# A change to a kernel

A Trainium2 kernel in Tile. Each change is traced through the code before it is run; then its result is given, and at the end why.

## The inputs

From the reference program:

~~~python
D_MODEL = 2048
BATCH = 1
SEQ = 512
DEPTH = 1
CHUNK = 64
QUERY_BLOCK = 128
D_MIX = D_MODEL
SB_WIDTH = D_MIX // 2
SB_HEADS = 8
SB_HEAD_DIM = SB_WIDTH // SB_HEADS
GLA_VALUE_WIDTH = D_MIX - SB_WIDTH
GLA_HEADS = 4
GLA_KEY_WIDTH = GLA_VALUE_WIDTH // 2
GLA_HEAD_K = GLA_KEY_WIDTH // GLA_HEADS
GLA_HEAD_V = GLA_VALUE_WIDTH // GLA_HEADS
GLA_GATE_RANK = 16
GLA_GATE_TAU = 16.0
NORM_EPS = 1e-6
SPLIT_SIZES = (SB_WIDTH, SB_WIDTH, SB_WIDTH, SB_WIDTH,
               GLA_KEY_WIDTH, GLA_KEY_WIDTH, GLA_VALUE_WIDTH,
               GLA_VALUE_WIDTH, GLA_GATE_RANK)
IN_WIDTH = sum(SPLIT_SIZES)
kernel_name = "hybrid_stickbreaking_gla_block"
_drawn_inputs = setup_inputs
def setup_inputs(seed: int = 0) -> dict:
    key = jax.random.key(seed)
    ks = jax.random.split(key, 11)
    f32 = jnp.float32
    x = jax.random.normal(ks[0], (BATCH, SEQ, D_MODEL), f32)
    norm_gain = 1.0 + 0.02 * jax.random.normal(ks[1], (DEPTH, D_MODEL), f32)
    w_in = jax.random.normal(ks[2], (DEPTH, D_MODEL, IN_WIDTH), f32) * D_MODEL ** -0.5
    sb_q_gain = 1.0 + 0.02 * jax.random.normal(ks[3], (DEPTH, SB_HEAD_DIM), f32)
    sb_k_gain = 1.0 + 0.02 * jax.random.normal(ks[4], (DEPTH, SB_HEAD_DIM), f32)
    sb_o_gain = 1.0 + 0.02 * jax.random.normal(ks[5], (DEPTH, SB_WIDTH), f32)
    gla_w_alpha = jax.random.normal(ks[6], (DEPTH, GLA_GATE_RANK, GLA_KEY_WIDTH), f32) * GLA_GATE_RANK ** -0.5
    gla_b_alpha = 0.1 * jax.random.normal(ks[7], (DEPTH, GLA_KEY_WIDTH), f32)
    gla_o_gain = 1.0 + 0.02 * jax.random.normal(ks[8], (DEPTH, GLA_VALUE_WIDTH), f32)
    w_out = jax.random.normal(ks[9], (DEPTH, D_MIX, D_MODEL), f32) * (0.5 * D_MIX ** -0.5)
    return {"x": x, "norm_gain": norm_gain, "w_in": w_in, "sb_q_gain": sb_q_gain,
            "sb_k_gain": sb_k_gain, "sb_o_gain": sb_o_gain, "gla_w_alpha": gla_w_alpha,
            "gla_b_alpha": gla_b_alpha, "gla_o_gain": gla_o_gain, "w_out": w_out}
def setup_inputs(seed=0):
    import zlib
    import numpy as np
    out = dict(_drawn_inputs(seed))
    spreads = {}
    factors = {'norm_gain': 5.157,
     'sb_q_gain': 8.0,
     'sb_k_gain': 8.0,
     'sb_o_gain': 8.0,
     'gla_b_alpha': 6.373,
     'gla_o_gain': 8.0}
    for name, (base, spread) in spreads.items():
        noise = np.random.default_rng([zlib.crc32(name.encode()), seed]).standard_normal(out[name].shape)
        drawn = base * np.exp(spread * noise) if base else spread * noise
        out[name] = __import__('jax').numpy.asarray(drawn.astype(out[name].dtype))
    for name, factor in factors.items():
        out[name] = (out[name] * factor).astype(out[name].dtype)
    return out
~~~

## The kernel

This version passes the check below. Lines that stand in the diff are not repeated here, as marked.

~~~python
from contextlib import ExitStack
import concourse.bass as bass
import concourse.tile as tile
from concourse import mybir
from concourse._compat import with_exitstack
F32 = mybir.dt.float32
F32R = mybir.dt.float32r
AF = mybir.ActivationFunctionType
ALU = mybir.AluOpType
PSUM = bass.MemoryType.PSUM
P = 128
S = 512
D = 2048
NK = D // P
NB = S // P
KU = 2
NU = NK // KU
NG_IN = 14
NG_OUT = 4
SBH = 8
GH = 4
RANK = 16
EPS = 1e-6
# ... lines 24 to 35 stand in the diff
    work = ctx.enter_context(tc.tile_pool(name="work", bufs=1))
    small = ctx.enter_context(tc.tile_pool(name="small", bufs=1))
# ... lines 38 to 49 stand in the diff
        return small.tile([P, n], F32, name=name, tag=f"sm{n}", bufs=16)
    def urgent():
        return tc.high_priority(offset=URGENT)
    turn = [0]
    def evac(dst, src, scale=None):
        turn[0] ^= 1
        if turn[0]:
            if scale is None:
                nc.scalar.copy(dst, src)
            else:
                nc.scalar.activation(dst, src, AF.Copy, scale=scale)
        elif scale is None:
            nc.vector.tensor_copy(dst, src)
        else:
            nc.vector.tensor_scalar(dst, src, scale, None, ALU.mult)
    def blocked(ap, n=NB):
        return ap.rearrange("p (b c) -> p b c", b=n)
    def spread(ap, n, c):
        return ap.rearrange("p (b o) -> p b o", o=1).broadcast_to([P, n, c])
    def weight_unit(src, tag):
        with urgent():
            st = wpool.tile([P, KU, S], F32, name=f"st_{tag}", tag="st", bufs=2)
            nc.sync.dma_start(st, src)
            hi = wpool.tile([P, KU, S], F32R, name=f"hi_{tag}", tag="hi", bufs=3)
            nc.scalar.copy(hi, st)
# ... lines 75 to 83 stand in the diff
                    k = u * KU + i
                    js = slice(j * P, (j + 1) * P)
                    first, last = k == 0, k == NK - 1
                    if tmajor:
                        terms = [(a_hi[k][:, js], hi[:, i, :]), (a_hi[k][:, js], lo[:, i, :]),
                                 (a_lo[k][:, js], hi[:, i, :])]
                    else:
# ... lines 91 to 124 stand in the diff
        nc.scalar.activation(y, y, AF.Exp, scale=-0.5)
        t = sm(f"t_{tag}", n)
        nc.vector.tensor_tensor(t, y, y, ALU.mult)
        nc.vector.scalar_tensor_tensor(t, t, -0.5, v, ALU.mult, ALU.mult)
        r = sm(f"r_{tag}", n)
        nc.vector.scalar_tensor_tensor(r, t, 1.5, y, ALU.add, ALU.mult)
        return r
    def rstd_of(ss, n, d, tag):
# ... lines 133 to 252 stand in the diff
                nc.vector.tensor_scalar(t, kvs[b], gm[h][:, b:b + 1], None, ALU.mult)
            else:
# ... lines 255 to 260 stand in the diff
            o = ptile(f"o{h}_{half}")
            for c in range(2):
# ... lines 263 to 271 stand in the diff
                b = half * 2 + c
# ... lines 273 to 299 stand in the diff
            with urgent():
                evac(t, acc[j])
            for h in range(4):
                junk = work.tile([P, P], F32, name=f"jq_{tag}{j}{h}", tag="junkq", bufs=1)
                nc.scalar.activation(junk, t[:, h * P:(h + 1) * P], AF.Square,
                                     accum_out=ss[:, j * 4 + h:j * 4 + h + 1])
            ns.append(t)
        v = sm(f"v_{tag}", 16)
        nc.vector.tensor_tensor(blocked(v), blocked(ss), spread(rstd2, NB, 4), ALU.mult)
        nc.vector.tensor_scalar(v, v, EPS, None, ALU.add)
        r = rsqrt(v, 16, tag)
# ... lines 311 to 325 stand in the diff
        nc.vector.tensor_tensor(lo, t, hi.bitcast(F32), ALU.subtract)
        return hi, lo, t
# ... lines 328 to 340 stand in the diff
        nc.scalar.activation(e, e, AF.Ln, bias=1.0)
        sp = e
        nc.vector.scalar_tensor_tensor(sp, ps, 0.0, e, ALU.max, ALU.add)
        for d in diag:
            ds = slice(d * P, (d + 1) * P)
            nc.gpsimd.affine_select(out=sp[:, ds], in_=sp[:, ds], compare_op=ALU.is_gt, fill=0.0,
                                    base=0, pattern=[[-1, P]], channel_multiplier=1)
        cs = wk(f"cs_{tag}")
        nc.vector.tensor_tensor_scan(cs[:, ::-1], rst[:, ::-1], sp[:, ::-1], 0.0, ALU.mult, ALU.add)
        nc.vector.tensor_tensor(cs, ps, cs, ALU.subtract)
        for d in diag:
            ds = slice(d * P, (d + 1) * P)
# ... lines 353 to 373 stand in the diff
            junk = work.tile([P, P], F32, name=f"ja{h}{tb}", tag="junkq", bufs=1)
# ... lines 375 to 413 stand in the diff
        for j in range(4):
            et = e0 + j
            z = wk(f"gz{et}")
            with urgent():
                nc.vector.tensor_tensor(z, acc[j], rbc, ALU.mult)
            e = wk(f"ge{et}")
            nc.scalar.activation(e, z, AF.Abs)
            nc.scalar.activation(e, e, AF.Exp, scale=-1.0)
            nc.scalar.activation(e, e, AF.Ln, bias=1.0)
# ... lines 423 to 434 stand in the diff
        cs = slice(g * S, (g + 1) * S)
# ... lines 436 to 442 stand in the diff
def _tiled(w, order=None):
    import numpy as np
    n = w.shape[1] // S
    t = w.reshape(NK, P, n, S)
    if order is not None:
        t = t[order]
    t = t.reshape(NU, KU, P, n, S).transpose(3, 0, 2, 1, 4)
    return np.ascontiguousarray(t)
def kernel(x, norm_gain, w_in, sb_q_gain, sb_k_gain, sb_o_gain, gla_w_alpha,
           gla_b_alpha, gla_o_gain, w_out):
    import numpy as np
    import concourse.bacc as bacc
    from concourse.bass_utils import run_bass_kernel_spmd
    a = np.asarray
    w = a(w_in)[0]
    rows = [a(norm_gain)[0].reshape(16, P), a(sb_q_gain)[0].reshape(1, P), a(sb_k_gain)[0].reshape(1, P),
            a(sb_o_gain)[0].reshape(8, P), a(gla_b_alpha)[0].reshape(4, P), a(gla_o_gain)[0].reshape(8, P)]
    arrays = {
        "x": np.ascontiguousarray(a(x)[0]),
        "xT": np.ascontiguousarray(a(x)[0].T),
        "w_in": _tiled(w[:, :NG_IN * S]),
        "w_lr": np.ascontiguousarray(w[:, NG_IN * S:].reshape(NK, P, RANK).transpose(1, 0, 2)),
        "w_alpha": np.ascontiguousarray(a(gla_w_alpha)[0]),
        "vecs": np.ascontiguousarray(np.concatenate(rows, 0).T),
        "w_out": _tiled(a(w_out)[0], list(range(8, 16)) + list(range(8))),
    }
    nc = bacc.Bacc("TRN2", target_bir_lowering=False, num_devices=1)
    args = [nc.dram_tensor(f"in_{k}", v.shape, mybir.dt.from_np(v.dtype), kind="ExternalInput").ap()
            for k, v in arrays.items()]
    o = nc.dram_tensor("out_0", (S, D), F32, kind="ExternalOutput").ap()
    with tile.TileContext(nc) as tc:
        body(tc, *args, o)
    r = run_bass_kernel_spmd(nc, [{f"in_{k}": v for k, v in arrays.items()}], core_ids=[0])
    return r.results[0]["out_0"].reshape(1, S, D)
~~~

## The check

Each version is built for the chip and then run in the instruction-level simulator with its race detector on. The run must end, and the outputs must be finite and agree with the reference within bounds. A version can fail by a data race, a semaphore race, a deadlock, NaN or inf, wrong values, a read of memory that it has not written, or a refusal by the build. The simulator fills memory that was never written with NaN and refuses most reads of bytes that still belong to an earlier tile. Tile gives a tile its slot at its first write; tiles of one tag take their slots in the order in which the code first writes them, while other ready work may be reordered; a deadlock over slots is found when the kernel is built.

## Change 1, to the kernel above

~~~diff
--- before.py
+++ after.py
@@ -24,12 +24,40 @@
 INV_TAU = 1.0 / 16.0
 HD_SCALE = float(P) ** -0.5
 V_NG, V_GQ, V_GK, V_GO, V_BA, V_GGO, NV = 0, 16, 17, 18, 26, 30, 38
-NWK, NRING = 10, 26
+NWK, NWT, NRING = 8, 6, 26
 URGENT = 1500
+LAT_W = 12.0
+class Sides:
+    def __init__(self):
+        self.t = 0.0
+        self.chains = []
+    def spawn(self, gen):
+        c = [gen, None, self.t]
+        self.chains.append(c)
+        self.advance(c)
+    def advance(self, c):
+        try:
+            y = next(c[0])
+        except StopIteration:
+            self.chains.remove(c)
+            return
+        c[1], c[2] = (y, self.t) if callable(y) else (None, self.t + y)
+    def step(self):
+        for c in self.chains:
+            if c[2] <= self.t and (c[1] is None or c[1]()):
+                self.advance(c)
+                return
+    def until(self, cond):
+        while not cond():
+            t = self.t
+            self.step()
+            if self.t == t:
+                self.t += 0.5
+    def idle(self):
+        return not self.chains
 @with_exitstack
 def body(ctx: ExitStack, tc: tile.TileContext, x, xT, w_in, w_lr, w_alpha, vecs, w_out, out):
     nc = tc.nc
-    nc.scalar.preload_act_table_set("natural_log_exp_and_others")
     const = ctx.enter_context(tc.tile_pool(name="const", bufs=1))
     hpool = ctx.enter_context(tc.tile_pool(name="hpool", bufs=1))
     wpool = ctx.enter_context(tc.tile_pool(name="wpool", bufs=1))
@@ -38,12 +66,29 @@
     ring = ctx.enter_context(tc.tile_pool(name="ring", bufs=1))
     pacc = ctx.enter_context(tc.tile_pool(name="pacc", bufs=4, space=PSUM))
     pside = ctx.enter_context(tc.tile_pool(name="pside", bufs=4, space=PSUM))
+    ctx.enter_context(tc.manual_schedule(engines={mybir.EngineType.PE}))
+    side = Sides()
+    def mm(o, l, r, **kw):
+        n = r.free_size()
+        slow = 4.0 if l.dtype == F32 or n < 256 else 1.0
+        side.t += n * slow * 0.422e-3
+        nc.tensor.matmul(o, l, r, **kw)
+    def transpose(o, i):
+        side.t += 0.109
+        nc.tensor.transpose(o, i, ident)
     def ptile(name):
         return pside.tile([P, S], F32, name=name, tag="side")
     def wk(name, dt=F32):
         return work.tile([P, S], dt, name=name, tag="wk", bufs=NWK)
+    held = [0]
     def rt(name, dt=F32):
+        held[0] += 1
+        assert held[0] <= NRING, name
         return ring.tile([P, S], dt, name=name, tag="ring", bufs=NRING)
+    def drop(n):
+        held[0] -= n
+    def room(n):
+        return lambda: held[0] + n <= NRING
     def spl(name):
         return work.tile([P, S], F32R, name=name, tag="spl", bufs=8)
     def sm(name, n):
@@ -75,9 +120,11 @@
             lo = wpool.tile([P, KU, S], F32R, name=f"lo_{tag}", tag="lo", bufs=3)
             nc.vector.tensor_tensor(lo, st, hi.bitcast(F32), ALU.subtract)
         return hi, lo
-    def product(src, a_hi, a_lo, tmajor, tag):
+    def product(src, a_hi, a_lo, tmajor, tag, before=None):
         acc = [pacc.tile([P, S], F32, name=f"acc_{tag}_{j}", tag="acc") for j in range(4)]
         for u in range(NU):
+            if before is not None:
+                before(u)
             hi, lo = weight_unit(src[u], f"{tag}_{u}")
             for j in range(4):
                 for i in range(KU):
@@ -91,34 +138,36 @@
                         terms = [(hi[:, i, js], a_hi[k]), (hi[:, i, js], a_lo[k]),
                                  (lo[:, i, js], a_hi[k])]
                     for n, (l, r) in enumerate(terms):
-                        nc.tensor.matmul(acc[j], l, r, start=first and n == 0, stop=last and n == 2)
+                        mm(acc[j], l, r, start=first and n == 0, stop=last and n == 2)
+                if u < NU - 1 or j == 3:
+                    side.step()
         return acc
+    with urgent():
+        nc.scalar.preload_act_table_set("natural_log_exp_and_others")
     vec = const.tile([P, NV], F32, name="vec")
-    nc.scalar.dma_start(vec, vecs)
     h_hi = [hpool.tile([P, S], F32R, name=f"h_hi{k}") for k in range(NK)]
     h_lo = [hpool.tile([P, S], F32R, name=f"h_lo{k}") for k in range(NK)]
-    with urgent():
-        for k in range(NK):
-            xk = rt(f"xk{k}")
-            nc.scalar.dma_start(xk, xT[k * P:(k + 1) * P, :])
-            g = vec[:, V_NG + k:V_NG + k + 1]
-            nc.scalar.activation(h_hi[k], xk, AF.Copy, scale=g)
-            nc.vector.scalar_tensor_tensor(h_lo[k], xk, g, h_hi[k].bitcast(F32), ALU.mult, ALU.subtract)
+    def load_h(u):
+        with urgent():
+            for k in range(u * KU, (u + 1) * KU):
+                xk = ring.tile([P, S], F32, name=f"xk{k}", tag="ring", bufs=NRING)
+                nc.sync.dma_start(xk, xT[k * P:(k + 1) * P, :])
+                if k == 0:
+                    nc.scalar.dma_start(vec, vecs)
+                g = vec[:, V_NG + k:V_NG + k + 1]
+                nc.scalar.activation(h_hi[k], xk, AF.Copy, scale=g)
+                nc.vector.scalar_tensor_tensor(h_lo[k], xk, g, h_hi[k].bitcast(F32), ALU.mult, ALU.subtract)
     ident = const.tile([P, P], F32, name="ident")
     nc.gpsimd.memset(ident, 1.0)
     nc.gpsimd.affine_select(out=ident, in_=ident, compare_op=ALU.is_equal, fill=0.0,
                             base=0, pattern=[[-1, P]], channel_multiplier=1)
-    ones = const.tile([P, S], F32, name="ones")
-    nc.gpsimd.memset(ones, 1.0)
-    blk = const.tile([P, S], F32, name="blk")
-    nc.gpsimd.memset(blk, 1.0)
-    nc.gpsimd.memset(blocked(blk)[:, :, 0:1], 0.0)
-    rstB = const.tile([P, S], F32, name="rstB")
-    nc.gpsimd.memset(rstB, 1.0)
-    nc.gpsimd.memset(rstB[:, 383:384], 0.0)
-    rstC = const.tile([P, S], F32, name="rstC")
-    nc.gpsimd.memset(rstC, 1.0)
-    nc.gpsimd.memset(rstC[:, 255:256], 0.0)
+    runs = const.tile([P, 2 * S], F32, name="runs")
+    nc.gpsimd.memset(runs, 1.0)
+    nc.gpsimd.memset(runs[:, S - 1:S], 0.0)
+    whole = runs[:, S:2 * S]
+    rstB = runs[:, P:P + S]
+    rstC = runs[:, 2 * P:2 * P + S]
+    ones = runs[:, S:S + P]
     def rsqrt(v, n, tag):
         y = sm(f"y_{tag}", n)
         nc.scalar.activation(y, v, AF.Ln)
@@ -133,120 +182,143 @@
         v = sm(f"v_{tag}", n)
         nc.vector.tensor_scalar(v, ss, 1.0 / d, EPS, ALU.mult, ALU.add)
         return rsqrt(v, n, tag)
-    ss16 = sm("ssx", 16)
-    for j in range(NB):
-        for i in range(4):
-            xt = rt(f"xt{j}_{i}")
-            nc.gpsimd.dma_start(xt, x[j * P:(j + 1) * P, i * S:(i + 1) * S])
-            nc.scalar.activation(xt, xt, AF.Square, accum_out=ss16[:, j * 4 + i:j * 4 + i + 1])
-    ss4 = sm("ssx4", NB)
-    nc.vector.tensor_reduce(ss4, blocked(ss16), mybir.AxisListType.X, ALU.add)
     rstd = const.tile([P, NB], F32, name="rstd")
-    nc.vector.tensor_copy(rstd, rstd_of(ss4, NB, D, "x"))
     rstd2 = const.tile([P, NB], F32, name="rstd2")
-    nc.vector.scalar_tensor_tensor(rstd2, rstd, 1.0 / P, rstd, ALU.mult, ALU.mult)
     rbc = const.tile([P, S], F32, name="rbc")
-    ps = ptile("rbc_ps")
-    for j in range(NB):
-        dg = work.tile([P, P], F32, name=f"dg{j}", tag="dg", bufs=2)
-        nc.vector.tensor_scalar(dg, ident, rstd[:, j:j + 1], None, ALU.mult)
-        nc.tensor.matmul(ps[:, j * P:(j + 1) * P], ones[:, 0:P], dg, start=True, stop=True)
-    nc.vector.tensor_copy(rbc, ps)
-    def by_token(src, tag):
-        acc = product(src, h_hi, h_lo, True, tag)
+    gqs = const.tile([P, 1], F32, name="gqs")
+    gk = vec[:, V_GK:V_GK + 1]
+    def x_norm():
+        ss16 = sm("ssx", 16)
+        for j in range(NB):
+            for i in range(4):
+                xt = wk(f"xt{j}_{i}")
+                nc.sync.dma_start(xt, x[j * P:(j + 1) * P, i * S:(i + 1) * S])
+                nc.scalar.activation(xt, xt, AF.Square, accum_out=ss16[:, j * 4 + i:j * 4 + i + 1])
+        ss4 = sm("ssx4", NB)
+        nc.vector.tensor_reduce(ss4, blocked(ss16), mybir.AxisListType.X, ALU.add)
+        nc.vector.tensor_copy(rstd, rstd_of(ss4, NB, D, "x"))
+        nc.vector.scalar_tensor_tensor(rstd2, rstd, 1.0 / P, rstd, ALU.mult, ALU.mult)
+        nc.vector.tensor_scalar(gqs, vec[:, V_GQ:V_GQ + 1], HD_SCALE, None, ALU.mult)
+        dgs = []
+        for j in range(NB):
+            dg = work.tile([P, P], F32, name=f"dg{j}", tag="dg", bufs=2)
+            nc.vector.tensor_scalar(dg, ident, rstd[:, j:j + 1], None, ALU.mult)
+            dgs.append(dg)
+            if j % 2:
+                yield 30.0 if j == 1 else 1.0
+                if j == 1:
+                    ps = ptile("rbc_ps")
+                for jj in (j - 1, j):
+                    mm(ps[:, jj * P:(jj + 1) * P], ones, dgs[jj], start=True, stop=True)
+        nc.vector.tensor_copy(rbc, ps)
+        done.add("rbc")
+    done = set()
+    qe, ke, gm = [], [], []
+    def decays():
+        lr_st = wk("lr_st")
+        nc.sync.dma_start(lr_st[:, 0:NK * RANK], w_lr)
+        wa = rt("wa")
+        nc.gpsimd.memset(wa, 0.0)
+        nc.sync.dma_start(wa[0:RANK, :], w_alpha)
+        nc.sync.dma_start(wa[RANK:2 * RANK, :], w_alpha)
+        blk = rt("blk")
+        nc.gpsimd.memset(blk, 1.0)
+        nc.gpsimd.memset(blocked(blk)[:, :, 0:1], 0.0)
+        lws = []
+        for q in range(4):
+            lw = spl(f"lr_w{q}")
+            nc.gpsimd.memset(lw.bitcast(F32), 0.0)
+            lw4 = blocked(lw)
+            src = lr_st[:, q * 4 * RANK:(q + 1) * 4 * RANK].rearrange("p (k r) -> p k r", k=4)
+            nc.scalar.copy(lw4[:, :, 0:RANK], src)
+            nc.vector.tensor_tensor(lw4[:, :, RANK:2 * RANK], src, lw4[:, :, 0:RANK].bitcast(F32), ALU.subtract)
+            lws.append(lw)
+        yield 40.0
+        yield lambda: "rbc" in done
+        ps = ptile("lr_ps")
+        for k in range(NK):
+            w = lws[k // 4][:, (k % 4) * P:(k % 4 + 1) * P]
+            mm(ps, w, h_hi[k], start=k == 0, stop=False)
+            mm(ps, w, h_lo[k], start=False, stop=k == NK - 1)
+            if k % 4 == 3 and k < NK - 1:
+                yield 0.0
+        lrT = wk("lrT")
+        nc.vector.tensor_tensor(lrT, ps, rbc, ALU.mult)
+        yield 2.5
+        for h in range(GH):
+            ps = ptile(f"lg{h}")
+            mm(ps, wa[:, h * P:(h + 1) * P], lrT, start=True, stop=True)
+            lg = wk(f"lgs{h}")
+            nc.scalar.activation(lg, ps, AF.Identity, bias=vec[:, V_BA + h:V_BA + h + 1])
+            e = wk(f"lge{h}")
+            nc.scalar.activation(e, lg, AF.Abs)
+            nc.scalar.activation(e, e, AF.Exp, scale=-1.0)
+            nc.scalar.activation(e, e, AF.Ln, bias=1.0)
+            nc.vector.scalar_tensor_tensor(lg, lg, 0.0, e, ALU.min, ALU.subtract)
+            cum = e
+            nc.vector.tensor_tensor_scan(cum, blk, lg, 0.0, ALU.mult, ALU.add)
+            mid = blocked(cum)[:, :, 63:64]
+            am = sm(f"amid{h}", NB)
+            nc.scalar.activation(am.rearrange("p (b o) -> p b o", o=1), mid, AF.Exp, scale=INV_TAU)
+            cp = lg
+            nc.vector.tensor_tensor(blocked(cp), blocked(cum), mid.broadcast_to([P, NB, P]), ALU.subtract)
+            qe_h, ke_h = rt(f"qe{h}"), rt(f"ke{h}")
+            nc.scalar.activation(qe_h, cp, AF.Exp, scale=INV_TAU)
+            nc.scalar.activation(ke_h, cp, AF.Exp, scale=-INV_TAU)
+            g = sm(f"gm{h}", 3)
+            nc.vector.tensor_tensor(g.rearrange("p (b o) -> p b o", o=1), blocked(qe_h)[:, 0:3, P - 1:P],
+                                    am[:, 1:4].rearrange("p (b o) -> p b o", o=1), ALU.mult)
+            nc.vector.scalar_tensor_tensor(qe_h, qe_h, HD_SCALE, rbc, ALU.mult, ALU.mult)
+            nc.vector.tensor_tensor(ke_h, ke_h, rbc, ALU.mult)
+            qe.append(qe_h), ke.append(ke_h), gm.append(g)
+            if h == GH - 1:
+                drop(2)
+            if h < GH - 1:
+                yield 3.0
+        done.add("decays")
+    def by_token(src, tag, before=None):
+        acc = product(src, h_hi, h_lo, True, tag, before)
         v = []
+        side.until(room(NB))
         for j in range(NB):
             t = rt(f"{tag}_{j}")
             with urgent():
                 evac(t, acc[j], rstd[:, j:j + 1])
             v.append(t)
         return v
-    gv = [by_token(w_in[10], "gv0")]
-    lr_st = wk("lr_st")
-    nc.scalar.dma_start(lr_st[:, 0:NK * RANK], w_lr)
-    wa = rt("wa")
-    nc.gpsimd.memset(wa, 0.0)
-    nc.scalar.dma_start(wa[0:RANK, :], w_alpha)
-    nc.scalar.dma_start(wa[RANK:2 * RANK, :], w_alpha)
-    ps = ptile("lr_ps")
-    for q in range(4):
-        lw = wk(f"lr_w{q}", F32R)
-        nc.gpsimd.memset(lw.bitcast(F32), 0.0)
-        lw4 = blocked(lw)
-        src = lr_st[:, q * 4 * RANK:(q + 1) * 4 * RANK].rearrange("p (k r) -> p k r", k=4)
-        nc.scalar.copy(lw4[:, :, 0:RANK], src)
-        nc.vector.tensor_tensor(lw4[:, :, RANK:2 * RANK], src, lw4[:, :, 0:RANK].bitcast(F32), ALU.subtract)
-        for i in range(4):
-            k = q * 4 + i
-            nc.tensor.matmul(ps, lw[:, i * P:(i + 1) * P], h_hi[k], start=k == 0, stop=False)
-            nc.tensor.matmul(ps, lw[:, i * P:(i + 1) * P], h_lo[k], start=False, stop=k == NK - 1)
-    lrT = wk("lrT")
-    nc.vector.tensor_tensor(lrT, ps, rbc, ALU.mult)
-    qe, ke, gm = [], [], []
-    for h in range(GH):
-        ps = ptile(f"lg{h}")
-        nc.tensor.matmul(ps, wa[:, h * P:(h + 1) * P], lrT, start=True, stop=True)
-        lg = wk(f"lgs{h}")
-        nc.scalar.activation(lg, ps, AF.Identity, bias=vec[:, V_BA + h:V_BA + h + 1])
-        e = wk(f"lge{h}")
-        nc.scalar.activation(e, lg, AF.Abs)
-        nc.scalar.activation(e, e, AF.Exp, scale=-1.0)
-        nc.scalar.activation(e, e, AF.Ln, bias=1.0)
-        nc.vector.scalar_tensor_tensor(lg, lg, 0.0, e, ALU.min, ALU.subtract)
-        cum = e
-        nc.vector.tensor_tensor_scan(cum, blk, lg, 0.0, ALU.mult, ALU.add)
-        mid = blocked(cum)[:, :, 63:64]
-        am = sm(f"amid{h}", NB)
-        nc.scalar.activation(am.rearrange("p (b o) -> p b o", o=1), mid, AF.Exp, scale=INV_TAU)
-        cp = lg
-        nc.vector.tensor_tensor(blocked(cp), blocked(cum), mid.broadcast_to([P, NB, P]), ALU.subtract)
-        qe_h, ke_h = rt(f"qe{h}"), rt(f"ke{h}")
-        nc.scalar.activation(qe_h, cp, AF.Exp, scale=INV_TAU)
-        nc.scalar.activation(ke_h, cp, AF.Exp, scale=-INV_TAU)
-        g = sm(f"gm{h}", 3)
-        nc.vector.tensor_tensor(g.rearrange("p (b o) -> p b o", o=1), blocked(qe_h)[:, 0:3, P - 1:P],
-                                am[:, 1:4].rearrange("p (b o) -> p b o", o=1), ALU.mult)
-        nc.vector.scalar_tensor_tensor(qe_h, qe_h, HD_SCALE, rbc, ALU.mult, ALU.mult)
-        nc.vector.tensor_tensor(ke_h, ke_h, rbc, ALU.mult)
-        qe.append(qe_h), ke.append(ke_h), gm.append(g)
-    gv.append(by_token(w_in[11], "gv1"))
-    onT = [None] * 16
     def decayed(src, f, tag):
         acc = product(src, h_hi, h_lo, False, tag)
         r = []
+        side.until(room(1))
         for h in range(GH):
             t = rt(f"{tag}d{h}")
             with urgent():
                 nc.vector.tensor_tensor(t, acc[h], f[h], ALU.mult)
+            drop(1)
             r.append(t)
         return r
-    ki = decayed(w_in[9], ke, "gk")
-    kin = []
-    for h in range(GH):
+    onT = [None] * 16
+    def gla_keys(h, kin):
+        yield 3.0
+        yield room(1)
         ps = ptile(f"kt{h}")
         for b in range(NB - 1):
             bs = slice(b * P, (b + 1) * P)
-            nc.tensor.transpose(ps[:, bs], ki[h][:, bs], ident)
+            transpose(ps[:, bs], ki[h][:, bs])
         t = rt(f"kin{h}")
         nc.vector.tensor_copy(t[:, :3 * P], ps[:, :3 * P])
-        kin.append(t)
-    qd = decayed(w_in[8], qe, "gq")
+        kin[h] = t
     def gla_head(h):
         v = gv[h // 2]
         vs = slice((h % 2) * 256, (h % 2) * 256 + 256)
-        ps = ptile(f"sc{h}")
-        for b in range(NB):
-            bs = slice(b * P, (b + 1) * P)
-            nc.tensor.matmul(ps[:, bs], ki[h][:, bs], qd[h][:, bs], start=True, stop=True)
-        sc = wk(f"scT{h}")
-        nc.scalar.copy(sc, ps)
-        nc.gpsimd.affine_select(out=blocked(sc), in_=blocked(sc), compare_op=ALU.is_ge, fill=0.0,
-                                base=0, pattern=[[0, NB], [1, P]], channel_multiplier=-1)
-        m = [None]
+        yield 3.0
+        yield lambda: h < 2 or onT[8 + 2 * (h - 2)] is not None
         kv0, kv1 = ptile(f"kv{h}_0"), ptile(f"kv{h}_1")
         kvs = [kv0[:, 0:256], kv0[:, 256:512], kv1[:, 0:256]]
         for b in range(3):
-            nc.tensor.matmul(kvs[b], kin[h][:, b * P:(b + 1) * P], v[b][:, vs], start=True, stop=True)
+            mm(kvs[b], kin[h][:, b * P:(b + 1) * P], v[b][:, vs], start=True, stop=True)
+        drop(1)
+        m = [None]
         for b in range(3):
             t = work.tile([P, 256], F32, name=f"m{h}_{b}", tag="mst", bufs=4)
             if b == 0:
@@ -255,6 +327,17 @@
                 nc.vector.tensor_tensor(t, kvs[b], m[b], ALU.add)
                 nc.vector.tensor_scalar(t, t, gm[h][:, b:b + 1], None, ALU.mult)
             m.append(t)
+        yield 0.0
+        ps = ptile(f"sc{h}")
+        for b in range(NB):
+            bs = slice(b * P, (b + 1) * P)
+            mm(ps[:, bs], ki[h][:, bs], qd[h][:, bs], start=True, stop=True)
+        drop(1)
+        sc = wk(f"scT{h}")
+        nc.scalar.copy(sc, ps)
+        nc.gpsimd.affine_select(out=blocked(sc), in_=blocked(sc), compare_op=ALU.is_ge, fill=0.0,
+                                base=0, pattern=[[0, NB], [1, P]], channel_multiplier=-1)
+        yield 6.0
         ss = sm(f"sso{h}", NB)
         on = []
         for half in range(2):
@@ -263,9 +346,9 @@
                 b = half * 2 + c
                 bs = slice(b * P, (b + 1) * P)
                 oc = o[:, c * 256:(c + 1) * 256]
-                nc.tensor.matmul(oc, sc[:, bs], v[b][:, vs], start=True, stop=b == 0)
+                mm(oc, sc[:, bs], v[b][:, vs], start=True, stop=b == 0)
                 if b > 0:
-                    nc.tensor.matmul(oc, qd[h][:, bs], m[b], start=False, stop=True)
+                    mm(oc, qd[h][:, bs], m[b], start=False, stop=True)
             t = wk(f"on{h}_{half}")
             evac(t, o)
             for c in range(2):
@@ -273,27 +356,28 @@
                 junk = work.tile([P, 256], F32, name=f"jo{h}_{b}", tag="junk", bufs=1)
                 nc.scalar.activation(junk, t[:, c * 256:(c + 1) * 256], AF.Square, accum_out=ss[:, b:b + 1])
             on.append(t)
+            if half == 0:
+                yield 0.0
+        drop(5 if h % 2 else 1)
         r = rstd_of(ss, NB, 256, f"o{h}")
         for half in range(2):
             nc.vector.tensor_tensor(blocked(on[half], 2), blocked(on[half], 2),
                                     spread(r[:, half * 2:half * 2 + 2], 2, 256), ALU.mult)
+        yield 10.0
+        yield room(2)
         for e in range(2):
             ps = ptile(f"ot{h}_{e}")
             for b in range(NB):
-                nc.tensor.transpose(ps[:, b * P:(b + 1) * P],
-                                    on[b // 2][:, (b % 2) * 256 + e * P:(b % 2) * 256 + (e + 1) * P], ident)
+                transpose(ps[:, b * P:(b + 1) * P],
+                          on[b // 2][:, (b % 2) * 256 + e * P:(b % 2) * 256 + (e + 1) * P])
             t = rt(f"gonT{h}_{e}")
             et = h * 2 + e
             evac(t, ps, vec[:, V_GGO + et:V_GGO + et + 1])
             onT[8 + et] = t
-    for h in range(GH):
-        gla_head(h)
-    gqs = const.tile([P, 1], F32, name="gqs")
-    nc.vector.tensor_scalar(gqs, vec[:, V_GQ:V_GQ + 1], HD_SCALE, None, ALU.mult)
-    gk = vec[:, V_GK:V_GK + 1]
-    def qk_normed(src, gain, tag):
+    def normed(src, gain, tag, ts):
         acc = product(src, h_hi, h_lo, True, tag)
         ns = []
+        side.until(room(NB))
         ss = sm(f"ss_{tag}", 16)
         for j in range(NB):
             t = rt(f"n_{tag}{j}")
@@ -311,15 +395,19 @@
         nc.vector.tensor_tensor(blocked(r), blocked(r), spread(rstd, NB, 4), ALU.mult)
         for j in range(NB):
             nc.vector.tensor_tensor(blocked(ns[j]), blocked(ns[j]), spread(r[:, j * 4:j * 4 + 4], 4, P), ALU.mult)
-        ts = []
-        for h in range(4):
-            ps = ptile(f"T_{tag}{h}")
-            for j in range(NB):
-                nc.tensor.transpose(ps[:, j * P:(j + 1) * P], ns[j][:, h * P:(h + 1) * P], ident)
-            t = rt(f"t_{tag}{h}")
-            evac(t, ps, gain)
-            ts.append(t)
-        return ts
+        def turned():
+            yield 16.0
+            for h in range(4):
+                yield room(1)
+                ps = ptile(f"T_{tag}{h}")
+                for j in range(NB):
+                    transpose(ps[:, j * P:(j + 1) * P], ns[j][:, h * P:(h + 1) * P])
+                t = rt(f"t_{tag}{h}")
+                evac(t, ps, gain)
+                ts.append(t)
+                yield 0.0
+            drop(4)
+        side.spawn(turned())
     def split(t, tag):
         hi, lo = spl(f"hi_{tag}"), spl(f"lo_{tag}")
         nc.vector.tensor_copy(hi, t)
@@ -328,13 +416,13 @@
     def scores(ps, q, k, tb):
         (qh, ql, qf), (kh, kl, kf) = q, k
         if tb == 0:
-            nc.tensor.matmul(ps, qf[:, 0:P], kf[:, 0:P], start=True, stop=True)
+            mm(ps, qf[:, 0:P], kf[:, 0:P], start=True, stop=True)
             return
         ts, n = slice(tb * P, (tb + 1) * P), (tb + 1) * P
-        nc.tensor.matmul(ps, qh[:, ts], kh[:, :n], start=True, stop=False)
-        nc.tensor.matmul(ps, qh[:, ts], kl[:, :n], start=False, stop=False)
-        nc.tensor.matmul(ps, ql[:, ts], kh[:, :n], start=False, stop=True)
-    def weights(ps, diag, rst, tag):
+        mm(ps, qh[:, ts], kh[:, :n], start=True, stop=False)
+        mm(ps, qh[:, ts], kl[:, :n], start=False, stop=False)
+        mm(ps, ql[:, ts], kh[:, :n], start=False, stop=True)
+    def weights(ps, diag, rst, tag, w):
         e = wk(f"e_{tag}")
         nc.scalar.activation(e, ps, AF.Abs)
         nc.scalar.activation(e, e, AF.Exp, scale=-1.0)
@@ -353,21 +441,67 @@
             nc.gpsimd.affine_select(out=cs[:, ds], in_=cs[:, ds], compare_op=ALU.is_gt, fill=-1e30,
                                     base=0, pattern=[[-1, P]], channel_multiplier=1)
         nc.scalar.activation(cs, cs, AF.Exp)
+        yield LAT_W
         pt = ptile(f"wT_{tag}")
         for b in range(4):
             bs = slice(b * P, (b + 1) * P)
-            nc.tensor.transpose(pt[:, bs], cs[:, bs], ident)
-        w = wk(f"w_{tag}")
+            transpose(pt[:, bs], cs[:, bs])
         evac(w, pt)
-        return w
-    def head_out(h, wts, v):
+    live = [0, 0]
+    def attention(g, qT, kT, v):
+        yield lambda: len(kT) == 4 and len(qT) == 4 and len(v) == 4
+        def bank(ps, diag, rst, tag, ready):
+            live[0] += 1
+            live[1] += 1
+            w = work.tile([P, S], F32, name=f"w_{tag}", tag="wT", bufs=NWT)
+            yield from weights(ps, diag, rst, tag, w)
+            live[0] -= 1
+            ready.append(w)
+        def blocks(w, lo, n):
+            return [w[:, (lo + i) * P:(lo + i + 1) * P] for i in range(n)]
+        def outs(h, n, c, ab):
+            yield lambda: len(c) == 1 and len(ab) == 2
+            yield 2.5
+            wts = [blocks(ab[1], 3, 1), blocks(c[0], 2 * n, 2), blocks(ab[1], 0, 3), blocks(ab[0], 0, 4)]
+            yield from head_out(h, wts, v, 2 + n)
+        free = lambda: live[0] < 3 and live[1] < NWT
+        for hp in range(2):
+            qk = []
+            for n in range(2):
+                h = 2 * hp + n
+                qk.append((split(qT[h], f"q{g}{h}"), split(kT[h], f"k{g}{h}")))
+            yield 4.0
+            yield free
+            ps = ptile(f"zC{g}{hp}")
+            for n in range(2):
+                scores(ps[:, n * 256:(n + 1) * 256], *qk[n], 1)
+            c = []
+            side.spawn(bank(ps, [1, 3], rstC, f"C{g}{hp}", c))
+            for n in range(2):
+                t = f"{g}{hp}{n}"
+                ab = []
+                yield free
+                ps = ptile(f"zA{t}")
+                scores(ps, *qk[n], 3)
+                side.spawn(bank(ps, [3], whole, f"A{t}", ab))
+                yield free
+                ps = ptile(f"zB{t}")
+                scores(ps[:, 0:384], *qk[n], 2)
+                scores(ps[:, 384:512], *qk[n], 0)
+                drop(2)
+                side.spawn(bank(ps, [2, 3], rstB, f"B{t}", ab))
+                side.spawn(outs(4 * g + 2 * hp + n, n, c, ab))
+    def head_out(h, wts, v, frees):
         hs = slice((h % 4) * P, (h % 4 + 1) * P)
         ps = ptile(f"a{h}")
         ss = sm(f"ssa{h}", 4)
         for tb in range(NB):
             ts = slice(tb * P, (tb + 1) * P)
             for sb in range(tb + 1):
-                nc.tensor.matmul(ps[:, ts], wts[tb][sb], v[sb][:, hs], start=sb == 0, stop=sb == tb)
+                mm(ps[:, ts], wts[tb][sb], v[sb][:, hs], start=sb == 0, stop=sb == tb)
+        live[1] -= frees
+        if h % 4 == 3:
+            drop(4)
         an = wk(f"an{h}")
         evac(an, ps)
         for tb in range(NB):
@@ -375,39 +509,32 @@
             nc.scalar.activation(junk, an[:, tb * P:(tb + 1) * P], AF.Square, accum_out=ss[:, tb:tb + 1])
         r = rstd_of(ss, 4, P, f"a{h}")
         nc.vector.tensor_tensor(blocked(an), blocked(an), spread(r, NB, P), ALU.mult)
+        yield 9.0
+        yield room(1)
         pt = ptile(f"aT{h}")
         for tb in range(NB):
             ts = slice(tb * P, (tb + 1) * P)
-            nc.tensor.transpose(pt[:, ts], an[:, ts], ident)
+            transpose(pt[:, ts], an[:, ts])
         t = rt(f"aonT{h}")
         evac(t, pt, vec[:, V_GO + h:V_GO + h + 1])
         onT[h] = t
-    def blocks(w, lo, n):
-        return [w[:, (lo + i) * P:(lo + i + 1) * P] for i in range(n)]
+    side.spawn(x_norm())
+    side.spawn(decays())
+    gv = [by_token(w_in[10], "gv0", load_h)]
+    gv.append(by_token(w_in[11], "gv1"))
+    ki = decayed(w_in[9], ke, "gk")
+    kin = [None] * GH
+    for h in range(GH):
+        side.spawn(gla_keys(h, kin))
+    qd = decayed(w_in[8], qe, "gq")
+    for h in range(GH):
+        side.spawn(gla_head(h))
     for g in range(2):
-        qT = qk_normed(w_in[0 + g], gqs, f"q{g}")
-        kT = qk_normed(w_in[2 + g], gk, f"k{g}")
-        v = by_token(w_in[4 + g], f"sv{g}")
-        for hp in range(2):
-            hh = (2 * hp, 2 * hp + 1)
-            wts = [[None] * 4, [None] * 4]
-            psc = ptile(f"zC{g}{hp}")
-            for n in range(2):
-                t = f"{g}{hp}{n}"
-                q, k = split(qT[hh[n]], f"q{t}"), split(kT[hh[n]], f"k{t}")
-                ps = ptile(f"zA{t}")
-                scores(ps, q, k, 3)
-                wts[n][3] = blocks(weights(ps, [3], ones, f"A{t}"), 0, 4)
-                ps = ptile(f"zB{t}")
-                scores(ps[:, 0:384], q, k, 2)
-                scores(ps[:, 384:512], q, k, 0)
-                w = weights(ps, [2, 3], rstB, f"B{t}")
-                wts[n][2], wts[n][0] = blocks(w, 0, 3), blocks(w, 3, 1)
-                scores(psc[:, n * 256:(n + 1) * 256], q, k, 1)
-            w = weights(psc, [1, 3], rstC, f"C{g}{hp}")
-            wts[0][1], wts[1][1] = blocks(w, 0, 2), blocks(w, 2, 2)
-            for n in range(2):
-                head_out(4 * g + 2 * hp + n, wts[n], v)
+        qT, kT, v = [], [], []
+        normed(w_in[0 + g], gqs, f"q{g}", qT)
+        normed(w_in[2 + g], gk, f"k{g}", kT)
+        side.spawn(attention(g, qT, kT, v))
+        v.extend(by_token(w_in[4 + g], f"sv{g}"))
     m_hi, m_lo = [None] * 16, [None] * 16
     for gi, e0 in ((12, 8), (13, 12), (6, 0), (7, 4)):
         acc = product(w_in[gi], h_hi, h_lo, False, f"g{gi}")
@@ -423,12 +550,15 @@
             nc.vector.scalar_tensor_tensor(e, z, 0.0, e, ALU.min, ALU.subtract)
             nc.scalar.activation(e, e, AF.Exp)
             nc.vector.tensor_tensor(e, z, e, ALU.mult)
+            assert onT[et] is not None, et
             nc.vector.tensor_tensor(e, e, onT[et], ALU.mult)
+            drop(1)
             hi = rt(f"mh{et}", F32R)
             lo = rt(f"ml{et}", F32R) if et >= 8 else spl(f"ml{et}")
             nc.scalar.copy(hi, e)
             nc.vector.tensor_tensor(lo, e, hi.bitcast(F32), ALU.subtract)
             m_hi[et], m_lo[et] = hi, lo
+    assert side.idle()
     order = [8, 9, 10, 11, 12, 13, 14, 15, 0, 1, 2, 3, 4, 5, 6, 7]
     mh, ml = [m_hi[i] for i in order], [m_lo[i] for i in order]
     for g in range(NG_OUT):
@@ -436,7 +566,7 @@
         acc = product(w_out[g], mh, ml, True, f"o{g}")
         for j in range(NB):
             xr = wk(f"xr{g}_{j}")
-            nc.scalar.dma_start(xr, x[j * P:(j + 1) * P, cs])
+            tc.keep_in_program_order(nc.sync.dma_start(xr, x[j * P:(j + 1) * P, cs]))
             with urgent():
                 nc.vector.tensor_tensor(xr, acc[j], xr, ALU.add)
             nc.sync.dma_start(out[j * P:(j + 1) * P, cs], xr)
~~~

### Trace

1. The diff, in order.
- Constants: `NWK` 10 to 8, new `NWT` 6; class `Sides` interleaves Python generators while the code is written out.
- `body`: PE under `manual_schedule`; wrappers `mm`, `transpose`; count `held` for tag "ring".
- `product`: `before(u)` hook and `side.step()`.
- Loads: the DMA into `vec` and the xT loads move into `load_h`; four const masks become views of `runs`.
- `x_norm`, `decays`, `gla_keys`, `gla_head`, `turned`, `attention`, `head_out` become generators; weights use tag "wT".
- Tail: new spawn order, a `drop` per gate tile, xr loads moved to the sync queue.

2. Masks. `runs` is [P, 1024], set to 1.0, with column 511 set to 0. `rstB = runs[:, P:P + S]` puts the zero at 511-128 = 383, and `rstC` puts it at 511-256 = 255, the two columns of the old tiles. `whole` is 512..1023 and `ones` is 512..639, both all ones. `blk` is now a ring tile, written by `nc.gpsimd.memset(blk, 1.0)` before the scans, and its drop follows the last scan. These close.

3. Space, in bytes per partition. h tiles 32*2048 = 65536; ring 26*2048 = 53248; wk 16384; wT 12288; spl 16384; st, hi, lo 8192+12288+12288 = 32768. That makes 196608. Const: vec 160, ident 512, runs 4096, rbc 2048, three small tiles 96, together 6912, giving 203520. dg 1024, mst 4096, junk 1024, junkq 512 give 210176. Small tags 16, 4 and 3, with 16 slots each, padded to 32 bytes: 1024+512+512, giving 212224. The Trainium skill's SBUF page puts about 208 KiB as usable, so it fits by about 600 bytes. This is tight, but not a fault on these numbers.

4. PSUM: pacc 4 plus pside 4 tiles of one 2 KiB bank are the 8 banks, unchanged. `kv0`, `kv1` and the o tiles come from pside. The matmuls through `mm` keep their start flags: `start=k == 0` in lr_ps, `start=True, stop=b == 0` on the first matmul into `oc` in gla_head. GpSimd instructions added here touch only SBUF tiles (`runs`, `wa`, `blk`, `lw`, `sc`). Closed.

5. Ring count. xk tiles bypass `held`, but their readers (the scalar activation and the vector subtract) do not wait on later PE work, so they free themselves. wa and blk make 2; gv0 and gv1 add 8; qe and ke add 8, peak 18, then `drop(2)` leaves 16. `decayed` needs `room(1)`, and each of its four trips adds 1 and drops 1. kin brings 20, and q0's four tiles 24. Each head then drops kin, ki and either 1 or 5, and adds 2 gonT. No stuck `until` shows in this early part.

6. wT. `live[1]` rises by 5 per pair (C, A0, B0, A1, B1) and `head_out` subtracts `2 + n`, so 2 and 3, sum 5. `free` holds it at 6 or below. Slots and count agree.

7. x_norm's PE use. `dg0` and `dg1` are written, then `yield 30.0`; on resumption `ps` is taken, and `mm` reads both before dg2 and dg3 need the two slots. `rstd` is set ahead of the yield, so gv0's evac at the end of its product has it. One 512-column matmul adds 0.216, one unit of 24 adds 5.2; the chain resumes in the sixth unit of gv0. Order on PE is sound.

8. Does every moved read have a written source? The old code ran `nc.scalar.dma_start(vec, vecs)` straight after `vec = const.tile(...)`. That line is removed. The only write of `vec` now is in `load_h`: `if k == 0: nc.scalar.dma_start(vec, vecs)`. `load_h` is reached only as `before(u)` inside `product`, first at u = 0 of `gv = [by_token(w_in[10], "gv0", load_h)]`.

9. Which reads of `vec` are written out before that? `gk = vec[:, V_GK:V_GK + 1]` is only a slice. In load_h itself the DMA precedes `g`'s use for k = 0. `decays` first reads `vec` in the Identity bias, after `yield 40.0`, which is late enough. That leaves `x_norm`: `nc.vector.tensor_scalar(gqs, vec[:, V_GQ:V_GQ + 1], HD_SCALE, None, ALU.mult)`.

10. When does that line run? `side.spawn(x_norm())` stands before the `gv` line. `spawn` calls `self.advance(c)`, and `advance` calls `next(c[0])` at once. The generator therefore runs its xt loads, rstd, rstd2, the gqs line, dg0 and dg1, and stops only at `yield 30.0` with j = 1. The gqs instruction is traced while `vec` has had no write at all. Then `side.spawn(decays())` runs to its first yield, and only then does load_h(0) trace the DMA.

11. Could scheduling rescue it? Dependencies follow the traced order of accesses: the read comes first and the DMA is a later write, so the later write must wait for the read rather than feed it. `vec` also gets its slot only at its first write, so at that read it has none. The high priority of load_h does not turn a write-after-read into a read-after-write. The read is of 128 by 1 elements of never-written bytes on every schedule. If it did execute, it would carry the simulator's NaN into gqs and on to the q evacuations `evac(t, ps, gain)`.

12. Remaining places. `onT[et]` is asserted before each gate product, and `assert side.idle()` needs the last chains drained by the gate products; the late timing is not fully simulated here. `tc.keep_in_program_order` on the xr loads reorders nothing in memory, since x is only read.

13. Weighing. The certain fault is the read of `vec` for gqs ahead of its only write. It is met at the beginning, before any weight product. The forecast is a refused read of unwritten memory; NaN in the output is the second form it might take. The tight space sum of step 3 and the unsimulated late chains are only possible.

Verdict before the run: it reads memory that it has not written, or goes out of bounds (chance of passing: 4 in 100).

### Result

The version read memory that it had not written, or went out of bounds.

~~~text
RuntimeError: Attempt to read data for sbuf tensor vec_82 (id: 6) accessed memory that's uninitialized
~~~

## Trying a fix

Steps 8 to 10 found it: `vec_82` (id: 6) is the tile `vec`, uninitialized because the `gqs` read in `x_norm` precedes load_h(0)'s DMA. That read must follow the DMA; after `yield 30.0` it does, keeping the new load order. No other printed read slips likewise.

~~~diff
--- before.py
+++ after.py
@@ -199,5 +199,4 @@
         nc.vector.tensor_copy(rstd, rstd_of(ss4, NB, D, "x"))
         nc.vector.scalar_tensor_tensor(rstd2, rstd, 1.0 / P, rstd, ALU.mult, ALU.mult)
-        nc.vector.tensor_scalar(gqs, vec[:, V_GQ:V_GQ + 1], HD_SCALE, None, ALU.mult)
         dgs = []
         for j in range(NB):
@@ -212,4 +211,5 @@
                     mm(ps[:, jj * P:(jj + 1) * P], ones, dgs[jj], start=True, stop=True)
         nc.vector.tensor_copy(rbc, ps)
+        nc.vector.tensor_scalar(gqs, vec[:, V_GQ:V_GQ + 1], HD_SCALE, None, ALU.mult)
         done.add("rbc")
     done = set()
~~~

`x_norm` resumes only from `side.step()` inside a product, after load_h(0) has traced the DMA, so the read follows the write. `gqs` is written before `done` gets "rbc", far ahead of the q evacuations in `turned`. No tile, slot or byte is added. What remains is what the fault hid: races and values in the rest of the run. Chance of passing: 86 in 100.

The patched version passed the check.

The pass confirms that moving the `gqs` line behind load_h(0) removes the read of unwritten bytes, and that the space, slots and late chains hold as built; the patched version was not run on a chip. The patch cures the fault. It gives up only the early issue of `gqs`, whose readers come later. Loading `vec` before `side.spawn(x_norm())` would also order the write first.

## Why change 1 failed

The rule comes from the message and the code: a VectorE read of bytes with no earlier write is refused, and a write recorded after the read cannot feed it. Before the change, the DMA into `vec` stood directly after the tile's declaration, ahead of every reader.

By the code a chip would be harmed: `gqs` would hold scaled leftover bytes, and it is the gain in `evac(t, ps, gain)` for the queries.

The trace in hindsight. The forecast was right, and steps 8 to 10 decided it. Step 1 is false in "four const masks become views of `runs`": of `ones`, `blk`, `rstB` and `rstC`, three become views and `blk` becomes a ring tile, as step 2 says. Step 3's sum recounts to 212224 bytes, about 600 under the usable space of about 208 KiB; the patched version adds no tile, and its passing build settles that doubt. Step 5 overstates two counts: by the yields `drop(2)` falls inside gv1's product, before gv1's four tiles are counted, and the first heads drop theirs inside q0's product, so neither 18 nor 24 is reached there; its conclusion is not harmed. Step 12 left `side.idle()` and the late timing open; the patched version keeps the spawn points and the yields, so its pass settles them. No second fault showed.

To carry over. When a load moves into a callback and its readers into generators, check what each generator runs up to its first yield at the moment it is spawned, and after each later yield when it is resumed. The bytes read there must have a write that was traced earlier, in the order in which the code runs; the place of the line in the file does not count.
